# A change to a kernel

A Trainium2 kernel in Tile. Each change is traced through the code before it is run; then its result is given, and at the end why.

## The inputs

From the reference program:

~~~python
D_MODEL = 1024
BATCH = 1
SEQ = 256
DEPTH = 2
N_MIXERS = 2
N_SUBLAYERS = 3
ATTN_HEADS = 8
ATTN_HEAD_DIM = D_MODEL // (2 * ATTN_HEADS)
ATTN_V_DIM = 2 * ATTN_HEAD_DIM
Q_BLOCK = 128
NUM_BUCKETS = 32
MAX_DISTANCE = 128
HGRN_EXPAND = 128
HGRN_HEADS = D_MODEL // HGRN_EXPAND
HGRN_FORGET_DIM = HGRN_HEADS * HGRN_EXPAND
HGRN_HEAD_V = D_MODEL // HGRN_HEADS
HGRN_CHUNK = 64
D_FF = 2816
N_ATTN_LAYERS = (DEPTH + 1) // 2
N_HGRN_LAYERS = DEPTH // 2
EPS = 1e-6
N_ATTN_LAYERS_2 = (DEPTH + 1) // 2
N_CONV_LAYERS = DEPTH // 2
RMS_EPS = 1e-6
HEAD_DIM = 64
N_Q_HEADS = D_MODEL // HEAD_DIM
N_KV_HEADS = 4
GROUP = N_Q_HEADS // N_KV_HEADS
WINDOW = 128
ROT_DIM = HEAD_DIM // 4
ROPE_THETA = 500000.0
QKV_DIM = (N_Q_HEADS + 2 * N_KV_HEADS) * HEAD_DIM
NEG_INF = -1e30
CONV_WIDTH = 3
PEER_HEADS = 8
N_KEYS = 128
N_EXPERTS = N_KEYS * N_KEYS
PEER_TOPK = 16
QUERY_DIM = 256
QUERY_HALF = QUERY_DIM // 2
TOKEN_BLOCK = 128
_drawn_inputs = setup_inputs
def setup_inputs(seed=0):
    out = dict(first_inputs(seed))
    for name, value in second_inputs(seed + 1).items():
        if name != "x":
            out[name + "_2"] = value
    return out
def setup_inputs(seed=0):
    import zlib
    import numpy as np
    out = dict(_drawn_inputs(seed))
    spreads = {}
    factors = {'norm_g': 3.098,
     'attn_q_gain': 8.0,
     'attn_k_gain': 8.0,
     'attn_subln_gain': 5.699,
     'hgrn_out_gain': 8.0,
     'norm_ffn_2': 19.325,
     'attn_q_norm_2': 4.54,
     'attn_k_norm_2': 3.767,
     'attn_sinks_2': 34.984}
    for name, (base, spread) in spreads.items():
        noise = np.random.default_rng([zlib.crc32(name.encode()), seed]).standard_normal(out[name].shape)
        drawn = base * np.exp(spread * noise) if base else spread * noise
        out[name] = jnp.asarray(drawn.astype(out[name].dtype))
    for name, factor in factors.items():
        out[name] = (out[name] * factor).astype(out[name].dtype)
    return out
~~~

## The kernel

This version passes the check below. Parts that the changes do not touch are left out, as marked.

~~~python
import math
from contextlib import ExitStack
import numpy as np
import concourse.bass as bass
import concourse.tile as tile
from concourse import mybir
F32 = mybir.dt.float32
F32R = mybir.dt.float32r
F16 = mybir.dt.float16
U32 = mybir.dt.uint32
I32 = mybir.dt.int32
AF = mybir.ActivationFunctionType
# ... lines 13 to 15 left out
T = 256
D = 1024
KD = D // P
# ... lines 19 to 30 left out
WEIGHTS = {
# ... lines 32 to 37 left out
    "attn2": [("attn2_v", 2), ("attn2_kq", 10), ("attn2_o", 8)],
# ... lines 39 to 47 left out
                    ("lam", 256), ("rel", 8)]:
        PAR[name] = (o, o + n)
        o += n
_par_layout()
# ... lines 52 to 58 stand in the diff
def _con_layout():
    o = 0
    for name, n in [("ident", 128), ("iota", 128), ("perm", 128), ("hot", 384), ("win", 256),
# ... lines 62 to 66 left out
def constants():
# ... lines 68 to 77 left out
    for m in range(384):
# ... lines 79 to 84 left out
        else:
            f = np.log(np.float32(d) / np.float32(16)) / np.float32(math.log(8.0)) * np.float32(16)
# ... lines 87 to 112 left out
class Forecast:
    HOP = 0.15
    LOAD = 2.0
    def __init__(self):
        self.clock = dict(pe=0.0, act=0.0, dve=0.0, dma=0.0)
        self.uses = {}
        self.slots = {}
    @staticmethod
    def place(ap):
# ... lines 122 to 124 left out
        hi = lo + sum(st * (n - 1) for st, n in dims[1:]) + 1
        return t, lo, hi
    def entries(self, ap):
        t, lo, hi = self.place(ap)
        name = t.name
        if name not in self.uses:
            meta = getattr(t, "tag_meta", None)
            before = 0.0
            if meta is not None:
                ring = self.slots.setdefault(t.tag, [])
                if len(ring) >= meta.bufs:
                    before = max([0.0] + [x for u in self.uses[ring[-meta.bufs]] for x in u[2:4]])
                ring.append(name)
            self.uses[name] = [[0, 1 << 30, before, before]]
        whole = str(getattr(t, "_space", "")).endswith(bass.MemoryType.PSUM)
# ... lines 140 to 145 stand in the diff
        for ap in ins:
            e = self.entries(ap)
            at = max([at] + [u[2] + self.HOP for u in e[3]])
            touched.append((e, 3))
        for ap in outs:
            e = self.entries(ap)
            at = max([at] + [max(u[2:4]) + (self.HOP if u[4:] != [engine] else 0.0) for u in e[3]])
            touched.append((e, 2))
        end = at + cost
        self.clock[engine] = end
        if engine == "dma":
            end += self.LOAD
        for (name, lo, hi, _), field in touched:
            for u in self.uses[name]:
                if u[0] == lo and u[1] == hi:
                    u[field] = max(u[field], end)
                    u[4:] = [engine]
                    break
            else:
                u = [lo, hi, 0.0, 0.0, engine]
                u[field] = end
                self.uses[name].append(u)
class Seen:
    def __init__(self, engine, name, forecast):
        self.engine, self.name, self.forecast = engine, name, forecast
    def __getattr__(self, op):
# ... lines 172 to 174 left out
        def call(*args, **kw):
# ... lines 176 to 181 left out
            if outs:
                self.forecast.add(self.name, self.cost(op, outs, ins), outs, ins)
# ... lines 184 to 200 left out
class Watched:
    def __init__(self, nc, forecast):
        self.nc = nc
        self.tensor = Seen(nc.tensor, "pe", forecast)
        self.scalar = Seen(nc.scalar, "act", forecast)
        self.vector = Seen(nc.vector, "dve", forecast)
        self.sync = Seen(nc.sync, "dma", forecast)
    def __getattr__(self, name):
        return getattr(self.nc, name)
class Kernel:
    def __init__(self, ctx, tc, a, out, stages):
        self.forecast = Forecast()
        self.ctx, self.tc, self.nc, self.a, self.out = ctx, tc, Watched(tc.nc, self.forecast), a, out
        self.waiting = []
        self.rings = {}
# ... lines 216 to 224 left out
    def go(self, chain):
        try:
            n = next(chain)
        except StopIteration:
            return
        if isinstance(n, tuple):
            self.waiting.append((n, chain))
# ... lines 232 to 238 stand in the diff
            for x in self.waiting:
                engine, *aps = x[0]
                now = clock["pe"]
                if engine != "pe":
                    if clock[engine] > now + BACKLOG:
                        continue
                    now = max(now, clock[engine])
                if self.due(engine, aps) <= now + 0.02:
                    self.waiting.remove(x)
# ... lines 248 to 251 left out
    def force(self):
        if self.waiting:
            x = min(self.waiting, key=lambda x: self.due(x[0][0], x[0][1:]))
            self.forecast.clock["pe"] = max(self.forecast.clock["pe"], self.due(x[0][0], x[0][1:]))
            self.waiting.remove(x)
            self.go(x[1])
        self.tick()
    def run_due(self):
        while True:
# ... lines 261 to 269 left out
    def drain(self):
        while self.pending or self.waiting:
            if self.waiting:
                self.force()
# ... lines 274 to 276 left out
    def make_plan(self):
# ... lines 278 to 292 left out
        for i, x in enumerate(w):
# ... lines 294 to 296 left out
            count[s] = count.get(s, 0) + 1
            if count[s] > 8:
                owed += ADA_RATE.get(s, 0.0)
            while owed >= 1.0 and ada:
# ... lines 301 to 311 left out
    def buffer(self, kind, n, dt):
        more = self.more.get(kind)
        if more is not None and self.owner[n] == self.stage:
# ... lines 315 to 319 left out
    def open_stage(self, stack, s):
        self.stage, self.more, self.turn = s, {}, {}
        for kind, n in zip(("raw", "whi", "wlo"), MORE.get(s, ())):
            self.more[kind] = (stack.enter_context(self.tc.tile_pool(name=f"{s}_{kind}", bufs=n)), n)
# ... lines 324 to 340 left out
    def loads(self):
        while self.n_dma < min(len(self.plan), self.n_proc + BASE["raw"]):
            self.dma_next()
        while self.n_dma < min(len(self.plan), self.n_proc + self.depth["raw"]):
# ... lines 345 to 347 left out
    def proc_next(self):
# ... lines 349 to 351 left out
        while self.n_dma <= self.n_proc:
# ... lines 353 to 365 left out
        else:
# ... lines 367 to 369 left out
            self.ada_done.add(i)
# ... lines 371 to 375 left out
    def take(self, name, i, held=0):
# ... lines 377 to 379 left out
        while self.n_w <= c + self.upcoming() - held and self.proc_next():
# ... lines 381 to 383 left out
        return h.rearrange("p (a b) -> p a b", b=P), l.rearrange("p (a b) -> p a b", b=P)
    def need_ada(self, cols):
        while not all(c in self.ada_done for c in cols):
# ... lines 387 to 393 stand in the diff
        ids = self.roles[role]
        i = ids[self.role_turn[role] % len(ids)]
        self.role_turn[role] += 1
        return self.tile(self.psum, [P, 512], F32, name=f"bank{i}")
    def tile(self, pool, shape, dtype, name, bufs=1):
        ring = self.rings.setdefault((id(pool), name), [])
# ... lines 400 to 406 stand in the diff
                self.go(x[1])
        tile = pool.tile(shape, dtype, name=name, bufs=bufs)
        ring.append(tile.tensor)
# ... lines 410 to 415 left out
    def par(self, name, i=None, n=1):
        o, e = PAR[name]
        return self.params[:, o:e] if i is None else self.params[:, o + i:o + i + n]
# ... lines 419 to 421 left out
    def rsqrt(self, ms):
        v = self.nc.vector
        n = ms.shape[-1]
        r = self.wk.tile([P, 3, 8], F32, name="rsq", bufs=3)
        x, y, b = r[:, 0, :n], r[:, 1, :n], r[:, 2, :n]
        v.tensor_scalar(x, ms, EPS, None, op0=OP.add)
        v.tensor_scalar(b.bitcast(I32), x.bitcast(I32), 1, None, op0=OP.logical_shift_right)
        v.tensor_scalar(y.bitcast(I32), b.bitcast(I32), -1.0, float(0x5f3759df), op0=OP.mult, op1=OP.add)
        v.tensor_scalar(x, x, -0.5, None, op0=OP.mult)
        for _ in range(3):
            v.tensor_mul(b, y, y)
# ... lines 433 to 447 stand in the diff
        return y
    def token_stats(self, ps, sq, w, n):
        for tt in range(2):
            self.nc.tensor.matmul(ps[:, tt * n:tt * n + n], sq[:, tt * P:tt * P + P], w, start=True, stop=True)
    def token_rows(self, ps, rs):
        for tt in range(2):
            self.nc.tensor.matmul(ps[:, tt * P:tt * P + P], rs[:, tt:tt + 1].to_broadcast([P, P]), self.ident,
                                  start=True, stop=True)
    def lead(self, s, ks=slice(0, KD)):
# ... lines 457 to 473 left out
        nc.vector.scalar_tensor_tensor(col(self.gain, 0), col(self.gain, 0), 1.0, col(self.params, g0),
                                       op0=OP.add, op1=OP.mult)
# ... lines 476 to 484 left out
    def squares(self, j):
# ... lines 486 to 489 left out
        else:
            sq = self.wk.tile([P, T], F32, name="sq", bufs=2)
            nc.scalar.activation(sq, self.xt[:, j], AF.Square)
            nc.vector.tensor_add(self.ss, self.ss, sq)
    def squares_pe(self, j):
        nc = self.nc
        if j == 0:
            self.ms = self.bank("ms")
        sq = self.wk.tile([P, T], F32, name="sq", bufs=2)
        nc.scalar.activation(sq, self.xt[:, j], AF.Square)
        for tt in range(2):
            nc.tensor.matmul(self.ms[:, tt:tt + 1], sq[:, tt * P:tt * P + P], self.ones_d,
                             start=j == 0 and tt == 0, stop=j == KD - 1, skip_group_check=True)
    def add(self, j, y, gate):
        if gate is None:
            self.nc.vector.tensor_add(self.xt[:, j], y, self.xt[:, j])
        else:
            self.nc.vector.scalar_tensor_tensor(self.xt[:, j], y, gate[:, j:j + 1], self.xt[:, j],
                                                op0=OP.mult, op1=OP.add)
        if self.next is None:
            self.nc.sync.dma_start(self.out[j], self.xt[:, j])
    def resid(self, j, y, gate):
        self.add(j, y, gate)
        if self.next is not None:
            self.unnormed(j)
            self.squares(j)
    def resids(self, acc, gate):
        y = lambda n: acc[n // 2][:, (n % 2) * T:(n % 2 + 1) * T]
        self.add(0, y(0), gate)
        for n in range(KD):
            if n < KD - 1:
                self.add(n + 1, y(n + 1), gate)
            if self.next is not None:
                self.unnormed(n)
        if self.next is not None:
            for n in range(KD):
                self.squares(n)
    def pair(self, names, cols, role, each=None):
        w = [self.take(*x, n) for n, x in enumerate(names)]
        ps = [self.bank(role) for _ in range(2)]
        for k in range(KD):
            if each is not None:
# ... lines 532 to 536 left out
    def rstd(self):
        if self.ss is not None:
            self.ms = self.bank("ms")
            self.token_stats(self.ms, self.ss, self.ones_d, 1)
        return self.rsqrt(self.ms[:, 0:2])
    def rstd_rows(self, y):
        row = self.bank("ms")
        self.token_rows(row, y)
        self.rs = self.wk.tile([P, T], F32, name="ss", bufs=1)
        self.nc.scalar.activation(self.rs, row[:, :T], AF.Copy)
    def complete(self, p, d):
        nc = self.nc
        nc.vector.tensor_mul(d, p[:, :T], self.rs)
        if self.shift is not None:
# ... lines 551 to 554 left out
    def normed_pair(self, names):
        nc, gain, shift = self.nc, self.gain, self.shift
        ts = {}
        def scaled(k):
            ts[k] = self.wk.tile([P, T], F32, name="t", bufs=3)
            nc.vector.scalar_tensor_tensor(ts[k], self.xt[:, k], gain[:, k:k + 1], self.rs, op0=OP.mult, op1=OP.mult)
        scaled(0)
        def normed(k):
# ... lines 563 to 565 left out
            if shift is None:
                self.halves(xh, xl, t)
            else:
                nc.scalar.activation(xh, t, AF.Identity, bias=shift[:, k:k + 1])
                nc.vector.scalar_tensor_tensor(xl, t, shift[:, k:k + 1], xh.bitcast(F32),
                                               op0=OP.add, op1=OP.subtract)
        return self.pair(names, T, "n", normed)
    def enter(self, names, dest):
# ... lines 574 to 582 left out
        return [self.complete(p, d) for p, d in zip(ps, dest)] + two
# ... lines 584 to 592 left out
    def features(self, name, i, cols=T, role="p"):
        h, l = self.take(name, i)
        ps = self.bank(role)
# ... lines 596 to 603 left out
    def out_proj(self, name, oh, ol, gate, ready=None, **roles):
        self.roles.update(roles)
        acc = [self.bank("acc") for _ in range(4)]
        for k in range(KD):
            while ready is not None and not ready(k):
                self.force()
            if k == KD - 1:
                g = gate() if gate is not None else None
                if self.next is not None:
                    self.lead(self.next)
            h, l = self.take(name, k)
            for n in range(KD):
                if n == KD // 2:
                    self.tick()
                else:
                    self.poll()
                self.mm3(acc[n // 2][:, (n % 2) * T:(n % 2 + 1) * T], h[:, n], l[:, n], oh[:, k], ol[:, k],
                         k == 0 and n % 2 == 0, k == KD - 1, skip=True)
            self.tick()
        self.drain()
        self.resids(acc, g)
    def tokens_v(self, name, dest):
        mm = self.nc.tensor.matmul
        acc = [self.bank("acc") for _ in range(4)]
        for k in range(KD):
            h, l = self.take(name, k)
            h, l = h.rearrange("p a b -> p (a b)"), l.rearrange("p a b -> p (a b)")
            for tt in range(2):
# ... lines 632 to 634 left out
                for part, (x, ws) in enumerate(((self.xh, (h, l)), (self.xl, (h,)))):
                    for w in ws:
                        for f in range(2):
                            mm(acc[2 * tt + f], x[:, k, s], w[:, f * 512:f * 512 + 512],
                               start=k == 0 and part == 0 and w is h, stop=k == KD - 1 and part == 1)
            self.tick()
        for i in range(4):
            self.nc.scalar.activation(dest[:, i // 2, (i % 2) * 512:(i % 2) * 512 + 512], acc[i], AF.Copy)
    def ffn(self, s):
        nc, wk = self.nc, self.wk
        layer, sub = SUB[s]
        self.banks(p=range(4), x=range(4, 8), e=range(4), n=[4, 5], ms=[6, 7])
        with self.tc.tile_pool(name=s, bufs=1) as pool:
# ... lines 648 to 664 left out
            if self.next is not None:
                self.lead(self.next)
            i = 0
            for j in range(KD):
                py = self.bank("x")
                for k in range(KF):
                    if i % 8 == 0:
                        h, l = self.take(s + "_dn", i // 8)
# ... lines 673 to 684 stand in the diff
        for ps, gain, dest in items:
            sq = self.hn.tile([P, T], F32, name="hsq", bufs=6)
            nc.scalar.activation(sq, ps[:, :T], AF.Square)
            x = self.hn.tile([P, T], F32, name="hx", bufs=8)
# ... lines 689 to 720 stand in the diff
        nc.tensor.transpose(tr[:, 0:128], p[:, 0:128], self.ident)
        nc.tensor.transpose(tr[:, 128:256], p[:, 128:256], self.ident)
        nc.tensor.transpose(tr[:, 256:384], p[:, 256:384], self.ident)
        nc.scalar.activation(aT, tr[:, :384], AF.Copy)
    def prepare_attn1(self, dram):
# ... lines 726 to 736 left out
        init = 0.8 - 0.6 * math.exp(-0.3 * SUB["attn1"][0])
# ... lines 738 to 740 left out
        for h in range(8):
            ps = self.bank("x")
# ... lines 743 to 756 left out
        nc.vector.tensor_scalar(lam[:, 5:6], lam[:, 4:5], -init, None, op0=OP.add)
    def attn1(self, s):
        nc, wk, tc = self.nc, self.wk, self.tc
# ... lines 760 to 766 stand in the diff
            nc.vector.tensor_scalar(qg[:, 1:2], self.par("sub"), -0.5 * (1.0 - init), None, op0=OP.mult)
            nc.vector.tensor_scalar(qg[:, 2:3], self.par("kg1"), -0.5, None, op0=OP.mult)
            un = [pool.tile([P, T], F32, name="un", bufs=4) for _ in range(4)]
# ... lines 770 to 772 left out
            qT = pool.tile([P, H, T], F32, name="qT")
            kT = pool.tile([P, H, T], F32, name="kT")
            oh = pool.tile([P, H, T], F32R, name="oh")
            ol = pool.tile([P, H, T], F32R, name="ol")
# ... lines 777 to 783 stand in the diff
                for c in range(2):
                    r = slice(64 * c, 64 * c + 64)
                    ps = self.bank("s")
                    nc.tensor.matmul(ps[:, 0:128], qT[r, h, 0:128], kT[r, h, 0:128], start=True, stop=True)
                    nc.tensor.matmul(ps[:, 128:384], qT[r, h, 128:256], kT[r, h, :], start=True, stop=True)
                    for qt, w in rows:
                        nc.vector.tensor_tensor_reduce(out=p[:, c, w], in0=ps[:, w],
                                                       in1=bias[:, h] if qt else bias[:, h, 128:256],
                                                       scale=1.0, scalar=-3.0e38, op0=OP.add, op1=OP.max,
                                                       accum_out=z[:, 2 * c + qt:2 * c + qt + 1])
                    nc.vector.tensor_scalar(z[:, 4 + 2 * c:6 + 2 * c], z[:, 2 * c:2 * c + 2], -1.0, None, op0=OP.mult)
                    yield "act", z[:, 4 + 2 * c:6 + 2 * c]
                    for qt, w in rows:
# ... lines 797 to 803 stand in the diff
                for qt, w in rows:
                    nc.vector.tensor_scalar(p[:, 1, w], p[:, 1, w], z[:, 14 + qt:15 + qt], None, op0=OP.mult)
# ... lines 806 to 817 stand in the diff
                nc.tensor.matmul(o[:, 128:256], v[:, 1, c], aT[:, 256:384], start=False, stop=True)
                sq = self.hn.tile([P, T], F32, name="hsq", bufs=6)
# ... lines 820 to 827 stand in the diff
                yield "dve", oh[:, h]
                nc.vector.tensor_sub(ol[:, h], t, oh[:, h].bitcast(F32))
                done.add(h)
            self.go(head(2, *first[4:6]))
            self.after(4, lambda: self.go(head(0, *first[0:2])))
# ... lines 833 to 839 stand in the diff
                k = self.features("attn1_qk", 2 * h + 1)
                self.go(head(h, q, k))
                self.tick()
            self.out_proj("attn1_o", oh, ol, lambda: self.gate(*SUB[s], 1.0), lambda k: k in done, r=[3], s=[4])
    def hgrn(self, s):
        nc, wk, tc = self.nc, self.wk, self.tc
# ... lines 846 to 852 stand in the diff
            nc.gpsimd.dma_start(reset, self.con("reset"))
            S = pool.tile([P, H, 4, P], F32, name="S")
            nc.gpsimd.memset(S, 0.0)
# ... lines 856 to 864 left out
            oh = pool.tile([P, H, T], F32R, name="oh")
            ol = pool.tile([P, H, T], F32R, name="ol")
            sg = pool.tile([P, H, T], F32, name="sg")
            def gates(h, f):
# ... lines 869 to 876 left out
                nc.vector.tensor_tensor_scan(g[:, h], reset, e, 0.0, OP.mult, OP.add)
                yield 1
                known.add(h)
            def parts(hs):
# ... lines 881 to 888 left out
                gc, uc, qc = ch(gg), ch(u), ch(qq)
                last = lambda c: gc[:, c::4, 63:64].to_broadcast([P, 4, 64])
                def same():
# ... lines 892 to 898 stand in the diff
                    m = work.tile([P, n], F32, name="m", bufs=4)
                    live.add(m.tensor.name)
                    mv, uv, gv, qv = (view(t, 2 * L) for t in (m, u, gg, qq))
                    ref = gv[:, :, L - 1:L].to_broadcast([P, n // (2 * L), L])
                    nc.vector.tensor_add(mv[:, :, :L], uv[:, :, :L], ref)
                    nc.vector.tensor_sub(mv[:, :, L:], gv[:, :, L:], ref)
                    yield "act", m
# ... lines 906 to 912 stand in the diff
                    live.add(m.tensor.name)
                    mc = ch(m)
                    for c in (0, 2):
                        nc.vector.tensor_add(mc[:, c::4], uc[:, c::4], last(c))
                    yield "act", m
                    for c in (0, 2):
                        nc.scalar.activation(mc[:, c::4], mc[:, c::4], AF.Exp)
                        nc.scalar.activation(mc[:, c + 1::4], gc[:, c + 1::4], AF.Exp)
# ... lines 921 to 927 stand in the diff
                    live.add(m.tensor.name)
                    mc = ch(m)
                    nc.vector.tensor_add(mc[:, 0::4], uc[:, 0::4], last(0))
# ... lines 931 to 933 left out
                    nc.vector.tensor_add(mc[:, 0::4], mc[:, 0::4], last(1))
                    yield "act", m
                    nc.scalar.activation(m, m, AF.Exp)
# ... lines 937 to 943 stand in the diff
                                         start=True, stop=True)
                    nc.scalar.activation(S[:, hs:hs + 4, 1], ps.rearrange("p (a b) -> p a b", b=P), AF.Copy)
                    live.remove(m.tensor.name)
                    scored.update((hs, hs + 2))
                def add_scores(i, a, b):
                    for hp in range(2):
                        ps = self.bank("s")
# ... lines 951 to 955 left out
                        dst = S[:, h0:h0 + 2].rearrange("p h (b w) s -> p (h b) w s", w=2)[:, :, 0]
                        nc.vector.copy_predicated(
# ... lines 958 to 964 stand in the diff
                for hs in (0, 4):
                    while len(known) < hs + 4:
                        yield 1
                    for f in parts(hs):
                        while len(live) >= 4:
                            yield 1
                        self.go(f())
                        yield PACE
# ... lines 973 to 979 stand in the diff
                nc.tensor.matmul(o[:, 0:256], v[:, 0, c], sh[:, 0:256], start=True, stop=False)
                nc.tensor.matmul(o[:, 128:256], v[:, 1, c], sh[:, 256:384], start=False, stop=True)
                sq = self.hn.tile([P, T], F32, name="hsq", bufs=4)
# ... lines 983 to 990 stand in the diff
                yield "dve", oh[:, h]
                nc.vector.tensor_sub(ol[:, h], t, oh[:, h].bitcast(F32))
                done.add(h)
            def silu(h, gp):
# ... lines 995 to 999 left out
                gated.add(h)
                return
                yield
            def heads():
                for h in range(H):
                    while h // 2 * 2 not in scored or h not in gated or h - len(done) >= 4:
# ... lines 1006 to 1016 left out
            for h in range(3, H):
                f = self.features("hgrn_fq", 2 * h)
                self.go(gates(h, f))
                self.tick()
                keep(h, self.features("hgrn_fq", 2 * h + 1))
# ... lines 1022 to 1040 stand in the diff
                cst[n] = pool.tile([P, e - o], F32, name=n)
                nc.gpsimd.dma_start(cst[n], self.con(n))
            qg = pool.tile([P, 2], F32, name="qg")
            nc.vector.tensor_scalar(qg[:, 0:1], self.par("qg2"), -0.5 / math.sqrt(64), None, op0=OP.mult)
# ... lines 1045 to 1047 left out
            acc = [self.bank("e") for _ in range(2)]
            for i in range(2):
                h, l = (x.rearrange("p a b -> p (a b)") for x in self.take("attn2_v", i))
                for kk in range(4):
                    k = 4 * i + kk
                    c = slice(kk * 256, kk * 256 + 256)
                    for tt in range(2):
                        r = slice(tt * P, tt * P + P)
                        for x, w in ((self.xh, h), (self.xh, l), (self.xl, h)):
                            nc.tensor.matmul(acc[tt][:, :256], x[:, k, r], w[:, c], start=k == 0 and x is self.xh
                                             and w is h, stop=k == KD - 1 and x is self.xl)
# ... lines 1059 to 1064 left out
            for tt in range(2):
                nc.scalar.activation(v[:, tt], acc[tt][:, :256], AF.Copy, scale=rstd[:, tt:tt + 1])
# ... lines 1067 to 1069 left out
            nc.scalar.preload_act_table_set(LN_EXP)
            qT = pool.tile([P, 8, T], F32, name="qT")
            kT = pool.tile([P, 2, T], F32, name="kT")
            oh = pool.tile([P, 8, T], F32R, name="oh")
            ol = pool.tile([P, 8, T], F32R, name="ol")
            made = [0] * 8
            done = set()
# ... lines 1077 to 1083 stand in the diff
                nc.vector.tensor_mul(a, x, cst["cos"])
                b = work.tile([P, T], F32, name="rb", bufs=3)
                nc.vector.tensor_mul(b, r, cst["sin"])
# ... lines 1087 to 1095 stand in the diff
                r = slice(64 * c, 64 * c + 64)
                kt = kT[r, j // 4]
                sink = self.par("sinks", qh)
                p = work.tile([P, 384], F32, name="p", bufs=9)
                z = work.tile([P, 10], F32, name="z", bufs=9)
                ps = self.bank("s")
                nc.tensor.matmul(ps[:, 0:128], qT[r, j, 0:128], kt[:, 0:128], start=True, stop=True)
                nc.tensor.matmul(ps[:, 128:384], qT[r, j, 128:256], kt, start=True, stop=True)
                rng = ((0, slice(0, 128), cst["win"][:, 128:256]), (1, slice(128, 384), cst["win"]))
                for qt, w, msk in rng:
                    nc.vector.tensor_tensor_reduce(out=p[:, w], in0=ps[:, w], in1=msk, scale=1.0, scalar=sink,
                                                   op0=OP.add, op1=OP.max, accum_out=z[:, qt:qt + 1])
# ... lines 1108 to 1112 left out
                nc.scalar.activation(z[:, 6:8], z[:, 2:4], AF.Exp, bias=sink)
                yield "dve", z[:, 4:8]
                nc.vector.tensor_add(z[:, 4:6], z[:, 4:6], z[:, 6:8])
# ... lines 1116 to 1126 stand in the diff
                for c in range(2):
                    w = slice(64 * (2 * (j // 4) + c), 64 * (2 * (j // 4) + c) + 64)
                    r = slice(64 * c, 64 * c + 64)
                    nc.tensor.matmul(o[r, 0:256], v[:, 0, w], aT[:, c, 0:256], start=True, stop=False)
                    nc.tensor.matmul(o[r, 128:256], v[:, 1, w], aT[:, c, 256:384], start=False, stop=True)
                nc.scalar.activation(oh[:, j], o[:, :T], AF.Copy)
                nc.vector.tensor_sub(ol[:, j], o[:, :T], oh[:, j].bitcast(F32))
                done.add(j)
            def chain(i, ps):
                self.go(rotated(ps, qg[:, 1:2] if i < 2 else qg[:, 0:1], kT[:, i] if i < 2 else qT[:, i - 2], i - 2))
            for i in range(10):
# ... lines 1138 to 1144 stand in the diff
        with tc.tile_pool(name="conv", bufs=1) as pool, tc.tile_pool(name="convw", bufs=2) as work:
            un = [pool.tile([P, T], F32, name="un", bufs=4) for _ in range(4)]
            first = self.enter([("conv_in", i) for i in range(6)], un)
            part = lambda i: first[i] if i < 6 else self.features("conv_in", i)
            oh = pool.tile([P, 8, T], F32R, name="oh")
            ol = pool.tile([P, 8, T], F32R, name="ol")
            for j in range(8):
# ... lines 1152 to 1159 left out
                nc.vector.scalar_tensor_tensor(y[:, 1:], z[:, :T - 1], w[1], y[:, 1:], op0=OP.mult, op1=OP.add)
                nc.vector.scalar_tensor_tensor(y[:, 2:], z[:, :T - 2], w[0], y[:, 2:], op0=OP.mult, op1=OP.add)
                bp = part(3 * j + 2)
                nc.vector.tensor_mul(y, bp[:, :T], y)
                self.halves(oh[:, j], ol[:, j], y)
            self.out_proj("conv_o", oh, ol, None)
    def peer(self, s):
# ... lines 1167 to 1170 left out
        self.banks(p=range(4), x=range(4, 8), acc=range(4), e=range(4), n=[4, 5], ms=[6, 7])
        with tc.tile_pool(name=s, bufs=1) as pool, tc.tile_pool(name=s + "g", bufs=2) as self.gp:
            slots = pool.tile([P, NJ, T], F32, name="slots")
# ... lines 1174 to 1178 left out
            qT = scratch(4096).rearrange("p (a t) -> p a t", t=T)
# ... lines 1180 to 1190 left out
            first = self.enter([(s + "_q", hp) for hp in range(6)], [qT[:, hp] for hp in range(4)])
# ... lines 1192 to 1194 left out
            ready = [0]
            def keys(hp):
                for tt in range(2):
                    if hp % 4 == 0:
                        sps[tt] = self.bank("x")
                    nc.tensor.matmul(sps[tt][:, (hp % 4) * P:(hp % 4 + 1) * P], qT[:, hp, tt * P:tt * P + P],
                                     sk[:, hp], start=True, stop=True)
                if hp % 4 == 3:
                    for tt in range(2):
                        nc.scalar.activation(sc[:, tt, hp - 3:hp + 1].rearrange("p h n -> p (h n)"), sps[tt], AF.Copy)
                    ready[0] = hp + 1
# ... lines 1206 to 1218 left out
            def choose():
                for hp in range(16):
                    while hp >= ready[0]:
# ... lines 1222 to 1283 left out
                v.tensor_reduce(z, e.rearrange("p t (h n) -> p t h n", n=16), AX.X, OP.add)
# ... lines 1285 to 1290 left out
                for t in range(2):
                    ps = self.bank("x")
# ... lines 1293 to 1299 left out
            def build():
                made, prod = [], []
                for t4 in range(T // 4 + 2):
# ... lines 1303 to 1313 left out
                    if 0 < t4 <= T // 4:
                        n, pm, qh, ql = made.pop(0)
                        ps = self.bank("x")
# ... lines 1317 to 1337 left out
            def steps():
                yield from choose()
                state["chosen"] = True
                yield from build()
            gen = steps()
            credit = [0.0]
            def work(us):
                credit[0] += us
                while credit[0] > 0.0:
                    c = next(gen, None)
                    if c is None:
# ... lines 1349 to 1353 left out
            for hp in range(6):
                if hp > 3:
                    nc.scalar.activation(qT[:, hp], first[hp][:, :T], AF.Copy)
                self.after(1 + hp // 3, lambda hp=hp: keys(hp))
            for hp in range(6, 16):
                ps = self.features(s + "_q", hp)
                nc.scalar.activation(qT[:, hp], ps[:, :T], AF.Copy)
# ... lines 1361 to 1372 left out
            for j in range(NJ):
                work(BUDGET)
                while j >= J_FREE and "chosen" not in state:
# ... lines 1376 to 1379 left out
            while state["t"] < T:
# ... lines 1381 to 1383 left out
            acc = [self.bank("acc") for _ in range(4)]
            made = [0]
            def make(upto):
                while made[0] < min(upto, NJ):
# ... lines 1388 to 1390 left out
            for j in range(NJ):
                make(j + 4)
                h, l = self.take(s + "_v", j)
                for n in range(KD):
                    self.mm3(acc[n // 2][:, (n % 2) * T:(n % 2 + 1) * T], h[:, n], l[:, n],
                             self.xh[:, j % 8, :T], self.xl[:, j % 8, :T], j == 0 and n % 2 == 0, j == NJ - 1, skip=True)
            if self.next is not None:
                self.lead(self.next)
            self.resids(acc, None)
# ... lines 1400 to 1402 left out
    def build(self):
# ... lines 1404 to 1408 left out
        self.psum = pool("psum", 1, space=bass.MemoryType.PSUM)
        self.banks(x=range(4), ms=[7])
        ctx.enter_context(tc.manual_schedule())
        self.make_plan()
        self.ada_done = set()
# ... lines 1414 to 1420 left out
        self.ones_p = const.tile([P, 1], F32, name="ones_p")
        self.eps = const.tile([P, 1], F32, name="eps")
        nc.vector.memset(self.eps, EPS)
        self.halves_w = const.tile([P, 2], F32, name="halves_w")
# ... lines 1425 to 1442 left out
        nc.vector.memset(self.ones_p, 1.0 / P)
        nc.vector.memset(self.halves_w, 0.0)
        nc.vector.memset(self.halves_w[0:64, 0:1], 1.0 / 64)
        nc.vector.memset(self.halves_w[64:128, 1:2], 1.0 / 64)
# ... lines 1447 to 1463 left out
        for s, self.next in zip(self.stages, self.stages[1:] + [None]):
# ... lines 1465 to 1477 left out
def layouts(v):
# ... lines 1479 to 1507 left out
    a["attn2_o"] = cont(v["attn_w_o_2"][0].reshape(16, 64, D)[order].reshape(KD, P, PIECE))
# ... lines 1509 to 1532 left out
def kernel(**inputs):
    import concourse.bacc as bacc
    from concourse.bass_utils import run_bass_kernel_spmd
    arrays = layouts({k: np.asarray(x) for k, x in inputs.items()})
    nc = bacc.Bacc("TRN2", target_bir_lowering=False, num_devices=1)
    aps = {k: nc.dram_tensor(k, x.shape, mybir.dt.from_np(x.dtype), kind="ExternalInput").ap()
           for k, x in arrays.items()}
    out = nc.dram_tensor("y", (KD, P, T), F32, kind="ExternalOutput").ap()
    with tile.TileContext(nc) as tc, ExitStack() as ctx:
        Kernel(ctx, tc, aps, out, STAGES).build()
# ... lines 1543 to 1545 left out
~~~

## The check

Each version is built for the chip and then run in the instruction-level simulator with its race detector on. The run must end, and the outputs must be finite and agree with the reference within bounds. A version can fail by a data race, a semaphore race, a deadlock, NaN or inf, wrong values, a read of memory that it has not written, or a refusal by the build. The simulator fills memory that was never written with NaN and refuses most reads of bytes that still belong to an earlier tile. Tile gives a tile its slot at its first write; tiles of one tag take their slots in the order in which the code first writes them, while other ready work may be reordered; a deadlock over slots is found when the kernel is built.

## Change 1, to the kernel above

~~~diff
--- before.py
+++ after.py
@@ -52,7 +52,7 @@
 BASE = {"raw": 3, "whi": 3, "wlo": 3}
 BUDGET = 1.3
 PACE = 2
-BACKLOG = 6.0
+BACKLOG = 2.0
 AHEAD = 4
 NPAR = PAR["lam"][0]
 CON = {}
@@ -140,6 +140,8 @@
         return name, lo, hi, [u for u in self.uses[name] if whole or (u[0] < hi and lo < u[1])]
     def ready(self, ap):
         return max([0.0] + [u[2] for u in self.entries(ap)[3]]) + self.HOP
+    def free(self, tensor):
+        return max([0.0] + [x for u in self.uses.get(tensor.name, ()) for x in u[2:4]]) + self.HOP
     def add(self, engine, cost, outs, ins):
         at = self.clock[engine]
         touched = []
@@ -232,7 +234,21 @@
         else:
             self.after(n, lambda: self.go(chain))
     def due(self, engine, aps):
-        return max([0.0] + [self.forecast.ready(x) for x in aps])
+        at = 0.0
+        for x in aps:
+            if isinstance(x, str):
+                ids = self.roles[x]
+                ring = self.rings.get((id(self.psum), f"bank{ids[self.role_turn[x] % len(ids)]}"))
+                if ring:
+                    if any(self.held(w, ring[-1]) for w in self.waiting):
+                        return math.inf
+                    at = max(at, self.forecast.free(ring[-1]))
+            else:
+                at = max(at, self.forecast.ready(x))
+        return at
+    @staticmethod
+    def held(waiting, tensor):
+        return any(not isinstance(a, str) and a.tensor is tensor for a in waiting[0][1:])
     def poll(self):
         clock = self.forecast.clock
         while True:
@@ -387,7 +403,6 @@
             assert self.plan[self.n_proc][0] == "a" or self.n_take == 0, self.plan[self.n_proc]
             self.proc_next()
     def banks(self, **roles):
-        self.stats = None
         self.roles = {r: list(b) for r, b in roles.items()}
         self.role_turn = dict.fromkeys(roles, 0)
     def bank(self, role):
@@ -400,7 +415,7 @@
         if len(ring) >= bufs:
             old = ring.pop(0)
             while True:
-                x = next((x for x in self.waiting if any(a.tensor is old for a in x[0][1:])), None)
+                x = next((x for x in self.waiting if self.held(x, old)), None)
                 if x is None:
                     break
                 self.waiting.remove(x)
@@ -433,15 +448,15 @@
             v.tensor_mul(b, b, x)
             v.scalar_tensor_tensor(y, b, 1.5, y, op0=OP.add, op1=OP.mult)
         return y
-    def rsqrt_t(self, ms):
+    def rsqrt_t(self, ms, bank):
         nc = self.nc
         n = ms.shape[-1]
         r = self.hn.tile([P, 2, 8], F32, name="rsqt", bufs=8)
         y, b = r[:, 0, :n], r[:, 1, :n]
-        yield "act", ms
+        yield "act", ms, bank
         nc.scalar.activation(y, ms, AF.Ln, bias=self.eps)
         nc.scalar.activation(y, y, AF.Exp, scale=-0.5)
-        yield "dve", y
+        yield "dve", y, bank
         nc.vector.tensor_mul(b, y, y)
         nc.vector.scalar_tensor_tensor(b, ms, EPS, b, op0=OP.add, op1=OP.mult)
         nc.vector.scalar_tensor_tensor(y, b, -3.0, y, op0=OP.add, op1=OP.mult)
@@ -673,12 +688,6 @@
                     self.mm3(py[:, :T], h[:, i % 8], l[:, i % 8], gh[:, k], gl[:, k], k == 0, k == KF - 1)
                     i += 1
                 self.resid(j, py[:, :T], gt)
-    def stat_cols(self, n):
-        if self.stats is None:
-            self.stats, self.stat_turn = self.bank("st"), 0
-        c = 8 * (self.stat_turn % 64)
-        self.stat_turn += 1
-        return self.stats[:, c:c + n]
     def head_norm(self, items):
         nc = self.nc
         sqs, xs = [], []
@@ -689,32 +698,30 @@
             nc.scalar.activation(x, ps[:, :T], AF.Copy, scale=gain)
             sqs.append(sq)
             xs.append(x)
-        yield "pe", *sqs
+        yield "pe", "r", *sqs
         n = 4 * len(items)
-        st = self.stat_cols(n)
+        b = self.bank("r")
         for i, sq in enumerate(sqs):
-            self.token_stats(st[:, 4 * i:], sq, self.halves_w, 2)
-        y = yield from self.rsqrt_t(st)
-        yield "act", y
+            self.token_stats(b[:, 4 * i:], sq, self.halves_w, 2)
+        y = yield from self.rsqrt_t(b[:, :n], b)
+        yield "act", y, b
         w = self.hn.tile([P, n, 64], F32, name="rx", bufs=3)
         nc.scalar.activation(w, y[:, :, None].to_broadcast([P, n, 64]), AF.Copy)
         w = w.rearrange("p (a b) c -> p a (b c)", b=2)
-        yield "pe", w
-        b = self.bank("r")
+        yield "pe", w, b
         for i in range(len(items)):
             for tt in range(2):
                 nc.tensor.matmul(b[:, i * T + tt * P:i * T + tt * P + P], w[:, 2 * i + tt], self.ident,
                                  start=True, stop=True)
         for i, (ps, gain, dest) in enumerate(items):
             nc.vector.tensor_mul(dest, xs[i], b[:, i * T:i * T + T])
-    def row_norm(self, sq, w):
-        st = self.stat_cols(2)
-        self.token_stats(st, sq, w, 1)
-        y = yield from self.rsqrt_t(st)
-        yield "pe", y
-        b = self.bank("r")
+    def row_norm(self, sq, w, b):
+        b = b[:, T:]
+        self.token_stats(b, sq, w, 1)
+        y = yield from self.rsqrt_t(b[:, 0:2], b)
+        yield "pe", y, b
         self.token_rows(b, y)
-        return b[:, :T]
+        return b
     def transposed_av(self, p, aT):
         nc = self.nc
         tr = self.bank("t")
@@ -760,7 +767,7 @@
         H = 8
         with tc.tile_pool(name="attn1", bufs=1) as pool, tc.tile_pool(name="attn1w", bufs=2) as work, \
                 tc.tile_pool(name="attn1n", bufs=2) as self.hn:
-            self.banks(p=[0, 1], st=[2], r=[3], s=[4], t=[4], o=[5], e=[0, 1, 3, 4], n=[5, 2], ms=[6, 7], acc=[0, 1, 6, 7])
+            self.banks(p=[0, 1], r=[2, 3], s=[4], t=[4], o=[5], e=[0, 1, 3, 4], n=[5, 2], ms=[6, 7], acc=[0, 1, 6, 7])
             bias, nlam, init = self.bias, self.nlam, self.lambda_init
             qg = pool.tile([P, 3], F32, name="qg")
             nc.vector.tensor_scalar(qg[:, 0:1], self.par("qg1"), -0.5 * 64 ** -0.5, None, op0=OP.mult)
@@ -777,7 +784,7 @@
             done, valued = set(), []
             def head(h, q, k):
                 yield from self.head_norm([(q, qg[:, 0:1], qT[:, h]), (k, qg[:, 2:3], kT[:, h])])
-                yield "pe", qT[:, h], kT[:, h]
+                yield "pe", "s", qT[:, h], kT[:, h]
                 p = work.tile([P, 2, 384], F32, name="p", bufs=3)
                 z = work.tile([P, 16], F32, name="z", bufs=3)
                 rows = ((0, slice(0, 128)), (1, slice(128, 384)))
@@ -797,7 +804,8 @@
                         i = 2 * c + qt
                         nc.scalar.activation(p[:, c, w], p[:, c, w], AF.Exp, bias=z[:, 4 + i:5 + i],
                                              accum_out=z[:, 8 + i:9 + i])
-                    yield "pe", qT[:, h], kT[:, h]
+                    if c == 0:
+                        yield "pe", "s"
                 yield "dve", z[:, 8:12]
                 nc.vector.reciprocal(z[:, 12:16], z[:, 8:12])
                 nc.vector.tensor_scalar(z[:, 14:16], z[:, 14:16], nlam, None, op0=OP.mult)
@@ -806,12 +814,12 @@
                 for qt, w in rows:
                     nc.vector.scalar_tensor_tensor(p[:, 0, w], p[:, 0, w], z[:, 12 + qt:13 + qt], p[:, 1, w],
                                                    op0=OP.mult, op1=OP.add)
-                yield "pe", p[:, 0]
+                yield "pe", "t", p[:, 0]
                 aT = work.tile([P, 384], F32, name="aT", bufs=4)
                 self.transposed_av(p[:, 0], aT)
                 while not valued:
                     yield 1
-                yield "pe", aT, v
+                yield "pe", "o", aT, v
                 o = self.bank("o")
                 c = slice(h * P, h * P + P)
                 nc.tensor.matmul(o[:, 0:256], v[:, 0, c], aT[:, 0:256], start=True, stop=False)
@@ -820,8 +828,8 @@
                 nc.scalar.activation(sq, o[:, :T], AF.Square)
                 x = self.hn.tile([P, T], F32, name="hx", bufs=8)
                 nc.scalar.activation(x, o[:, :T], AF.Copy, scale=qg[:, 1:2])
-                yield "pe", sq
-                rs = yield from self.row_norm(sq, self.ones_p)
+                yield "pe", sq, o
+                rs = yield from self.row_norm(sq, self.ones_p, o)
                 t = wk.tile([P, T], F32, name="t", bufs=3)
                 nc.vector.tensor_mul(t, x, rs)
                 nc.scalar.activation(oh[:, h], t, AF.Copy)
@@ -833,7 +841,7 @@
             self.after(8, lambda: self.go(head(1, *first[2:4])))
             self.tokens_v("attn1_v", v)
             valued.append(True)
-            self.roles.update(r=[3, 6], s=[4, 7])
+            self.roles.update(r=[3, 6], s=[4, 7], o=[5, 2])
             for h in range(3, H):
                 q = self.features("attn1_qk", 2 * h)
                 self.tick()
@@ -846,7 +854,7 @@
         H = 8
         with tc.tile_pool(name="hgrn", bufs=1) as pool, tc.tile_pool(name="hgrnw", bufs=2) as work, \
                 tc.tile_pool(name="hgrnn", bufs=2) as self.hn:
-            self.banks(p=[0, 1], x=[2, 3], s=[2, 3, 6, 7], o=[4], st=[5], r=[4], e=range(4), n=[4, 5], ms=[6, 7], acc=[0, 1, 6, 7])
+            self.banks(p=[0, 1], x=[2, 3], s=[2, 3, 6, 7], o=[4, 5], e=range(4), n=[4, 5], ms=[6, 7], acc=[0, 1, 6, 7])
             lev = pool.tile([P, 8, P], F32, name="lev")
             nc.gpsimd.dma_start(lev.rearrange("p a b -> p (a b)"), self.con("lev"))
             reset = pool.tile([P, T], F32, name="reset")
@@ -892,7 +900,7 @@
                     m = work.tile([P, n], F32, name="m", bufs=4)
                     live.add(m.tensor.name)
                     nc.scalar.activation(m, kk, AF.Exp)
-                    yield "pe", m
+                    yield "pe", "s", m
                     self.go(add_scores(0, m, qq))
                 def level(i):
                     L = 1 << i
@@ -906,7 +914,7 @@
                     nc.scalar.activation(m, m, AF.Exp)
                     yield "dve", m
                     nc.vector.tensor_mul(mv[:, :, L:], mv[:, :, L:], qv[:, :, L:])
-                    yield "pe", m
+                    yield "pe", "s", m
                     self.go(add_scores(i + 1, m, m))
                 def chunks():
                     m = work.tile([P, n], F32, name="m", bufs=4)
@@ -921,7 +929,7 @@
                     yield "dve", m
                     for c in (0, 2):
                         nc.vector.tensor_mul(mc[:, c + 1::4], mc[:, c + 1::4], qc[:, c + 1::4])
-                    yield "pe", m
+                    yield "pe", "s", m
                     self.go(add_scores(7, m, m))
                 def halves():
                     m = work.tile([P, n], F32, name="m", bufs=4)
@@ -937,7 +945,7 @@
                     yield "dve", m
                     mv, qv = view(m, T), view(qq, T)
                     nc.vector.tensor_mul(mv[:, :, P:], mv[:, :, P:], qv[:, :, P:])
-                    yield "pe", m
+                    yield "pe", "s", m
                     ps = self.bank("s")
                     for x in range(4):
                         nc.tensor.matmul(ps[:, x * P:x * P + P], m[:, x * T:x * T + P], m[:, x * T + P:x * T + T],
@@ -958,7 +966,7 @@
                             dst, lev[:, i:i + 1].bitcast(U32).to_broadcast([P, 4, P]),
                             ps.rearrange("p (a b) -> p a b", b=P))
                         if hp == 0:
-                            yield "pe", b
+                            yield "pe", "s", b
                     live.remove(a.tensor.name)
                 return [same] + [lambda i=i: level(i) for i in range(6)] + [chunks, halves]
             def groups():
@@ -973,7 +981,7 @@
                     yield 4
             known, scored, gated, done, live = set(), set(), set(), set(), set()
             def head(h):
-                yield "pe", v, S[:, h]
+                yield "pe", "o", v, S[:, h]
                 o = self.bank("o")
                 c = slice(h * P, h * P + P)
                 sh = S[:, h].rearrange("p a b -> p (a b)")
@@ -983,8 +991,8 @@
                 nc.scalar.activation(sq, o[:, :T], AF.Square)
                 x = self.hn.tile([P, T], F32, name="hx", bufs=5)
                 nc.vector.scalar_tensor_tensor(x, o[:, :T], hog[:, h:h + 1], sg[:, h], op0=OP.mult, op1=OP.mult)
-                yield "pe", sq
-                rs = yield from self.row_norm(sq, self.ones_p)
+                yield "pe", sq, o
+                rs = yield from self.row_norm(sq, self.ones_p, o)
                 t = wk.tile([P, T], F32, name="t", bufs=3)
                 nc.vector.tensor_mul(t, x, rs)
                 nc.scalar.activation(oh[:, h], t, AF.Copy)
@@ -1022,19 +1030,19 @@
                 self.tick()
             self.roles["s"] = [2, 3]
             self.tokens_v("hgrn_v", v)
-            self.roles.update(s=[2, 3, 7], r=[6])
+            self.roles.update(s=[2, 3, 7], o=[4, 5, 6])
             self.go(heads())
             for h in range(H):
                 gp = self.features("hgrn_g", h)
                 self.go(silu(h, gp))
                 self.tick()
-            self.roles.update(s=[3], r=[2])
+            self.roles.update(s=[3], o=[2, 4, 5])
             self.out_proj("hgrn_o", oh, ol, lambda: self.gate(*SUB[s], 1.0), lambda k: k in done)
     def attn2(self, s):
         nc, wk, tc = self.nc, self.wk, self.tc
         with tc.tile_pool(name="attn2", bufs=1) as pool, tc.tile_pool(name="attn2w", bufs=2) as work, \
                 tc.tile_pool(name="attn2n", bufs=2) as self.hn:
-            self.banks(p=[0, 1], v=[0, 1], st=[4], r=[5, 2], s=[6, 3], t=[7], o=[7], e=range(4), n=[4, 5], ms=[6, 7], acc=[0, 1, 2, 3])
+            self.banks(p=[0, 1], v=[0, 1], r=[4, 5, 2], s=[6, 3], t=[7], o=[7], e=range(4), n=[4, 5], ms=[6, 7], acc=[0, 1, 2, 3])
             cst = {}
             for n in ("perm", "win", "cos", "sin"):
                 o, e = CON[n]
@@ -1077,7 +1085,7 @@
             def rotated(ps, gain, dest, j):
                 x = work.tile([P, T], F32, name="x", bufs=7)
                 yield from self.head_norm([(ps, gain, x)])
-                yield "pe", x
+                yield "pe", "r", x
                 r = self.bank("r")[:, :T]
                 nc.tensor.matmul(r, cst["perm"], x, start=True, stop=True)
                 a = work.tile([P, T], F32, name="ra", bufs=3)
@@ -1087,9 +1095,9 @@
                 nc.vector.tensor_add(dest, a, b)
                 if j >= 0:
                     aT = work.tile([P, 2, 384], F32, name="aT", bufs=5)
-                    yield "pe", dest, kT
+                    yield "pe", "s", dest, kT
                     self.go(head(j, 0, aT))
-                    yield "dve", dest
+                    yield "pe", "s", dest
                     self.go(head(j, 1, aT))
             def head(j, c, aT):
                 qh = 4 * c + j if j < 4 else 8 + 4 * c + j - 4
@@ -1116,11 +1124,11 @@
                 nc.vector.reciprocal(z[:, 8:10], z[:, 4:6])
                 for qt, w, msk in rng:
                     nc.vector.tensor_scalar(p[:, w], p[:, w], z[:, 8 + qt:9 + qt], None, op0=OP.mult)
-                yield "pe", p
+                yield "pe", "t", p
                 self.transposed_av(p, aT[:, c])
                 made[j] += 1
                 if made[j] == 2:
-                    yield "pe", aT
+                    yield "pe", "o", aT
                     values(j, aT)
             def values(j, aT):
                 o = self.bank("o")
@@ -1138,7 +1146,7 @@
                 chain(i, first[i] if i < 4 else self.features("attn2_kq", i))
                 if i > 3:
                     self.tick()
-            self.out_proj("attn2_o", oh, ol, None, lambda k: k in done, r=[5], s=[6])
+            self.out_proj("attn2_o", oh, ol, None, lambda k: k in done, r=[4, 5], s=[6])
     def conv(self, s):
         nc, wk, tc = self.nc, self.wk, self.tc
         self.banks(p=range(4), x=range(4, 8), acc=range(4), e=range(4), n=[4, 5], ms=[6, 7])
~~~

### Trace

1. The diff in order:
   - `BACKLOG` goes from 6.0 to 2.0, which alters when chains are emitted.
   - `Forecast.free` is new, and `due` now accepts role names and may return `math.inf`. `held` is factored out and used in `tile`.
   - `rsqrt_t` takes `bank` and lists it in its yields.
   - `stat_cols`, the `st` role and `self.stats` go away.
   - `head_norm` puts statistics and broadcast rows in one `r` bank. `row_norm` puts them in columns 256 to 511 of the `o` bank.
   - attn1: `r=[2,3]`, later `[3,6]` then `[3]`; `o=[5]`, later `[5,2]`.
   - hgrn: `o=[4,5]`, then `[4,5,6]`, then `[2,4,5]`; no `r`.
   - attn2: `r=[4,5,2]`, then `[4,5]`.
   - Many yields gain a role name, and some lose or change operands.

2. `head_norm`, statistics. With two items n = 8. `token_stats(b[:, 4 * i:], sq, self.halves_w, 2)` writes columns 0-1 and 2-3 for item 0, then 4-5 and 6-7 for item 1. `b[:, :n]` reads 0 to 7, so every byte is written. With one item (attn2) n = 4 and columns 0 to 3 are written. The `rsqt` tile is `[P, 2, 8]`, so it holds eight.

3. `head_norm`, overwrite. Do the rows destroy statistics still needed? The last read of `ms` is `scalar_tensor_tensor(b, ms, EPS, b, ...)` on VectorE, emitted before `yield "pe", w, b`. The row matmuls write columns 0 to 511 of the same tile afterwards in code, so the tracked write-after-read dependency orders them. Each has `start=True, stop=True`. The Trainium skill's PSUM page says `first_mm` clears bits and not data, so the second matmul leaves the first one's columns intact.

4. `row_norm`. `b = b[:, T:]` covers columns 256 to 511. `token_stats(b, sq, w, 1)` writes 256 and 257, and `b[:, 0:2]` reads exactly those. `token_rows` then writes 256 to 383 and 384 to 511, and the returned 256-column view matches `x` of width T.
   - Is the accumulation in columns 0 to 255 still open when the statistics start? Both `o` matmuls are emitted earlier, the second with `stop=True`. Nothing adds into `o` later, so cleared bits change no sum.
   - Can PE collide with ScalarE reading the same bank? `Square` and `Copy` on `o[:, :T]` are emitted first and belong to the same tile. Same-bank accesses of two engines within a tensor are serialized, which the PSUM rules of the Trainium skill require even for different columns. In hgrn the VectorE read forming `x` precedes the statistics likewise. Closed.

5. Bank lifetime. A chain now keeps `b` or `o` across several yields. Can another caller take that bank meanwhile? `tile` pops `old` and loops `x = next((x for x in self.waiting if self.held(x, old)), None)`, running the holder until it no longer lists the tile.
   - Holding yields in head_norm: `"act", ms, bank`, `"dve", y, bank`, `"act", y, b`, `"pe", w, b`. Every suspension lists the bank; the final multiply follows without another yield.
   - For `o`: `"pe", sq, o`, two in `rsqrt_t`, then `"pe", y, b`. That `b` is a slice whose `.tensor` is the same. `tensor_mul(t, x, rs)` follows before `yield "dve", oh[:, h]`.
   - No bank is requested between these points, so forcing a holder does not recurse into the same ring.

6. `due` with strings. Ring keys are `(id(self.psum), f"bank{i}")`, the form used by `tile`; `ring[-1]` is a tensor, and `free` looks up `tensor.name`, the key used by `entries`. `held` skips strings before `.tensor`. `math` is imported. Every named role exists in its stage: attn1 has r, s, t, o; hgrn has s, o; attn2 has r, s, t, o. The `role_turn` entries exist from `banks`, and the index is taken modulo the new length after an update.

7. Infinity. Could `force` take a minimum that is infinite and put it in the PE clock? A chain gets infinity only if some waiting chain holds the bank. Each holder yield in step 5 carries no role name, so its `due` is finite. The minimum therefore exists and is finite. With no holder `free` is finite.

8. Bank overlap during accumulations.
   - attn1 `tokens_v` uses 0, 1, 6, 7 while r is 2, 3, s and t are 4 and o is 5: disjoint. In `out_proj` r=3, s=t=4, o=5 or 2, still disjoint.
   - hgrn `tokens_v` has s at 2, 3 and o at 4, 5. `out_proj` has s=3 and o=2, 4, 5 against 0, 1, 6, 7.
   - attn2 `out_proj` accumulates in 0 to 3, with r 4, 5, s 6, t and o 7.
   - `roles.update` precedes the acc allocations. A chain still holding bank 6 (attn1 r, hgrn o) or bank 2 (attn2 r) is driven out by step 5's loop.

9. attn1 entry. `first[4:6]` are PSUM results in banks from n=[5,2]. `self.go(head(2, *first[4:6]))` emits both `Square` and `Copy` reads before its first yield. Then r may take bank 2; those reads are already emitted. Closed.

10. Changed order: could a query head in attn2 read `kT` before its writer is emitted? Chains 0 and 1 are launched first and pass the same stages as chain 2. After `yield "pe", "r", x` the printed lines through `tensor_add(dest, a, b)` show no further yield. The waiting list is scanned from the front and chain 0's `x` is forecast earlier, so chain 2 does not gain a stage. The second head's `yield "pe", "s", dest` follows the first head's, with `dest` already written. A margin, though forecast driven.

11. Slot rings. Could later `r` or `t` grants leave too many `hsq`, `hx`, `p` or `aT` live? hgrn launches a head only when `h - len(done) < 4`, within hsq 4 and hx 5. In attn1 the first three heads fit p=3 and aT=4; later heads come one per two features. attn2 has p=9, aT=5, x=7. A smaller `BACKLOG` delays chains, but polls follow every feature. The scheduling lines that bound the worst case are left out; the printed lines show no overflow.

12. The removed `yield "pe", qT, kT` after c = 1 only drops a pause; `yield "dve", z[:, 8:12]` follows. No semaphore is written by hand.

13. Forecast: correctness rests on code order, which the dependency tracking preserves. The riskiest new access is the statistics and rows in the upper half of `o`, closed by the earlier reads of the same tile and by `yield "pe", y, b` keeping it held. Residual doubt is a slot deadlock from altered chain order. Passing is expected.

Verdict before the run: it passes the check (chance of passing: 77 in 100).

### Result

The version deadlocked.

~~~text
DeadlockException: Deadlock detected!
Tile raw_14821 (needed by I-14822, InstDMACopy from kernel.py::178) is waiting for a slot of tag 'raw' (without tag= or offset=, a tile's tag is its name) of pool 'raw' (bufs=3); all of that tag's slots are held by raw_13961, raw_14563, raw_14774.
Tile x_14125 (needed by I-14284, InstTensorTensor from kernel.py::178) is waiting for a slot of tag 'x' (without tag= or offset=, a tile's tag is its name) of pool 'attn2w' (bufs=7); all of that tag's slots are held by x_13931, x_13936, x_13941, x_13946, x_14006, x_14042, x_14081.
Tile bank5_14292 (needed by I-14293, InstMatmult from kernel.py::178) is waiting for a slot of tag 'bank5' (without tag= or offset=, a tile's tag is its name) of pool 'psum' (bufs=1); all of that tag's slots are held by bank5_14266.
If the tiles on a line above must be live at the same time, raise bufs= for their tag or give some of them another tag.
  line 1549, in kernel: with tile.TileContext(nc) as tc, ExitStack() as ctx:
~~~

## Trying a fix

The middle line is decisive: `x_14125` is the eighth rotary `x`, tag of 7, and its first write `I-14284` is the multiply in `head_norm`. Counting from it, tile and instruction numbers fit one rotation in bank 4 and then `bank5_14292` with `I-14293`, a rotation matmul. So no earlier chain's rotation reads came before `I-14284`; VectorE waits there, and bank 5 stays held by `bank5_14266`, likely that multiply's input. The `raw` wait is likely a consequence. The change made `yield "pe", "r", x` compete with held statistics banks, so norms overtake rotations. Step 11 wrongly trusted x=7: attn2 launches ten chains without a bound. A repair must bound launches. Counting finished query pairs covers `x`, `p`, `z` and `aT` together; more `x` buffers would cover only `x`.

~~~diff
--- before.py
+++ after.py
@@ -1144,4 +1144,6 @@
                 self.go(rotated(ps, qg[:, 1:2] if i < 2 else qg[:, 0:1], kT[:, i] if i < 2 else qT[:, i - 2], i - 2))
             for i in range(10):
+                while i - 2 - len(done) >= 4:
+                    self.force()
                 chain(i, first[i] if i < 4 else self.features("attn2_kq", i))
                 if i > 3:
~~~

At most four query pairs are then unfinished, with the two key chains before them: six `x` for seven slots, eight `p` and `z` for nine, four `aT` for five, six `hsq` for six. The wait stands before `features`, so no projection bank is unread while it forces. Bank holders always have a finite `due`, so `force` can advance. Left-out `tick` lines and forced emission order, above all keys before queries, are the remaining risks, and a later stage may hide another fault. Chance of passing: 73 in 100.

The patched version passed the check.

The run confirms that bounding launches removes the deadlock; it does not separate `x` from `p`, `z` and `aT`, and nothing was run on a chip. The patch cures the fault, giving up overlap beyond four unfinished pairs. "A repair must bound launches" is too strong: rotating in the bank already held would also limit `x`. No printed line caps the attn1 `head` launches either, with `p` at three; that they passed here rests on emission order.

## Why change 1 failed

The deciding rule comes from the section "The check": a tile takes its slot at its first write, and a deadlock over slots is found at the build. A write that comes before the reads that would free its slot, on an engine that keeps that order, cannot be satisfied.

Before the change the same `bufs=7` and the same uncapped loop stood. There `yield "pe", x` waited only for `x`, and `head_norm` took `r` only after its statistics, so rotations likely ran sooner. That was ordering, not a cap.

On a chip. The build stops while the instructions are being ordered, so no program exists and nothing reaches a chip.

The trace in hindsight. Step 11 went wrong: "the printed lines show no overflow". It listed `x=7` without comparing it with `for i in range(10)`, and trusted that "polls follow every feature". The printed code bounds `head` in hgrn by `h - len(done) >= 4`, but nothing bounded `rotated`; the patched version adds a bound of that form. No printed line of attn2 capped the chains, and the message shows that the left-out lines did not keep them within seven. Step 13 named the slot deadlock only as residual doubt, and its expectation of a pass was wrong.

Step 10 assumed that chains keep their stage order from forecasts, and asked only about `kT`. Step 5 traced holders being driven out correctly but did not ask what they write on the way: the last `tensor_mul` takes an `x` slot, then the chain stops at `yield "pe", "r", x`. Step 7 showed that a finite `due` exists, not that rotations get their turn.

To carry over. When a change makes chains wait for a shared bank before they release a tile, count how many chains can write that tile before the first release, and compare that count, or the cap where a printed line sets one, with `bufs`.
